# A change to a kernel

A Trainium2 kernel in Tile. Each change is traced through the code before it is run; then its result is given, and at the end why.

## The inputs

From the reference program:

~~~python
D_MODEL = 1024
BATCH = 1
SEQ = 128
DEPTH = 1
DEC_BATCH = 1
DEC_SEQ = 512
PAST_LEN = 256
GRID_W = 64
D_MIX = D_MODEL
D_RWKV = D_MIX // 2
HEAD_A = 64
N_HEADS_A = D_RWKV // HEAD_A
D_FNET = D_MIX // 4
N_FNET_GROUPS = 4
FNET_GW = D_FNET // N_FNET_GROUPS
D_POOL = D_MIX - D_RWKV - D_FNET
POOL_WINDOWS = (2, 4, 8, 16)
POOL_GW = D_POOL // len(POOL_WINDOWS)
DECAY_LORA = 64
AAA_LORA = 64
GATE_LORA = 128
N_DIR = 2
D_FF = 4 * D_MODEL
RMS_EPS = 1e-6
GN_EPS = 64e-5
R_OFF = 0
K_OFF = R_OFF + D_RWKV
V_OFF = K_OFF + D_RWKV
WD_OFF = V_OFF + D_RWKV
AD_OFF = WD_OFF + N_DIR * DECAY_LORA
GD_OFF = AD_OFF + N_DIR * AAA_LORA
SHIFT_END = GD_OFF + GATE_LORA
F_OFF = SHIFT_END
P_OFF = F_OFF + D_FNET
D_IN = P_OFF + D_POOL
kernel_name = "hybrid_rwkv7_fnet_pool_prefix_dit_step"
F32 = jnp.float32
_drawn_inputs = setup_inputs
def setup_inputs(seed: int = 0) -> dict:
    key = jax.random.key(seed)
    ks = jax.random.split(key, 32)
    nrm = lambda k, shape, s: jax.random.normal(k, shape, F32) * s
    D = D_MODEL
    return {
        "x_prompt": nrm(ks[0], (BATCH, SEQ, D), 1.0),
        "x_sample": nrm(ks[1], (DEC_BATCH, DEC_SEQ, D), 1.0),
        "state_wkv": nrm(ks[2], (DEC_BATCH, DEPTH, N_DIR, N_HEADS_A, HEAD_A, HEAD_A), 0.5),
        "c": nrm(ks[3], (DEC_BATCH, D), 1.0),
        "c_ctx": nrm(ks[4], (D,), 1.0),
        "w_ada": nrm(ks[5], (DEPTH, D, 6 * D), 0.5 * D ** -0.5),
        "b_ada": nrm(ks[6], (DEPTH, 6 * D), 0.02),
        "norm1_g": 1.0 + nrm(ks[7], (DEPTH, D), 0.05),
        "w_in": nrm(ks[8], (DEPTH, D, D_IN), D ** -0.5),
        "mu_shift": jax.random.uniform(ks[9], (DEPTH, SHIFT_END), F32),
        "w0": jax.random.uniform(ks[10], (DEPTH, N_DIR, D_RWKV), F32, -6.0, -1.0),
        "w_up": nrm(ks[11], (DEPTH, N_DIR, DECAY_LORA, D_RWKV), 0.1 * DECAY_LORA ** -0.5),
        "a0": nrm(ks[12], (DEPTH, N_DIR, D_RWKV), 0.1),
        "a_up": nrm(ks[13], (DEPTH, N_DIR, AAA_LORA, D_RWKV), 0.1 * AAA_LORA ** -0.5),
        "g_up": nrm(ks[14], (DEPTH, GATE_LORA, D_RWKV), GATE_LORA ** -0.5),
        "k_k": 0.85 + nrm(ks[15], (DEPTH, D_RWKV), 0.05),
        "k_a": 1.0 + nrm(ks[16], (DEPTH, D_RWKV), 0.05),
        "r_k": nrm(ks[17], (DEPTH, N_HEADS_A, HEAD_A), 0.1),
        "ln_x_w": 1.0 + nrm(ks[18], (DEPTH, D_RWKV), 0.05),
        "ln_x_b": nrm(ks[19], (DEPTH, D_RWKV), 0.02),
        "w_fnet": nrm(ks[20], (DEPTH, N_FNET_GROUPS, FNET_GW, FNET_GW), FNET_GW ** -0.5),
        "w_pool": nrm(ks[21], (DEPTH, len(POOL_WINDOWS), POOL_GW, POOL_GW), POOL_GW ** -0.5),
        "pool_scale": 1.0 + nrm(ks[22], (DEPTH, D_POOL), 0.05),
        "w_out": nrm(ks[23], (DEPTH, D_MIX, D), D_MIX ** -0.5),
        "norm2_g": 1.0 + nrm(ks[24], (DEPTH, D), 0.05),
        "w_ff1": nrm(ks[25], (DEPTH, D, D_FF), D ** -0.5),
        "w_ff2": nrm(ks[26], (DEPTH, D_FF, D), D_FF ** -0.5),
        "final_norm_g": 1.0 + nrm(ks[27], (D,), 0.05),
    }
def setup_inputs(seed=0):
    import zlib
    import numpy as np
    out = dict(_drawn_inputs(seed))
    spreads = {}
    factors = {'state_wkv': 6.341,
     'w_up': 6.604,
     'ln_x_w': 8.0,
     'ln_x_b': 48.388,
     'pool_scale': 8.0,
     'norm2_g': 4.065}
    for name, (base, spread) in spreads.items():
        noise = np.random.default_rng([zlib.crc32(name.encode()), seed]).standard_normal(out[name].shape)
        drawn = base * np.exp(spread * noise) if base else spread * noise
        out[name] = __import__('jax').numpy.asarray(drawn.astype(out[name].dtype))
    for name, factor in factors.items():
        out[name] = (out[name] * factor).astype(out[name].dtype)
    return out
~~~

## The kernel

This version passes the check below. Parts that the changes do not touch are left out, as marked.

~~~python
import itertools
import math
from contextlib import ExitStack
from types import SimpleNamespace
import numpy as np
import concourse.bass as bass
import concourse.bacc as bacc
import concourse.tile as tile
from concourse import mybir
from concourse.bass_utils import run_bass_kernel_spmd
F32 = mybir.dt.float32
F32R = mybir.dt.float32r
# ... lines 13 to 16 left out
P = 128
D = 1024
KB = 8
NP_ = 128
NS = 512
NT = NP_ + NS
# ... lines 23 to 25 left out
NJ = 4
# ... lines 27 to 51 left out
AH = 2
SLT = 1000000000
# ... lines 54 to 56 left out
EWO = 0
EPL = 1
# ... lines 59 to 70 left out
URG = 0.4
RB = 2
# ... lines 73 to 75 left out
MR = 0.15
# ... lines 77 to 81 left out
GE = 200.0
SCHED = ("BL", "BP", "MR", "GAP", "DGAP", "EPS", "DN", "LA", "UG", "URG", "BE", "GE", "SLT", "NB", "BN", "PB")
STAGES = [{"BL": 500.0, "LA": 2, "BP": 6000.0, "GE": 100.0}, {"BE": 200.0, "MR": 0, "GE": 200.0}, {"BP": 4000.0, "NB": 4, "EPS": 50.0}, {"UG": 4}]
LATS = dict(PP=0.0, PV=197.0, PS=197.0, PG=197.0, VP=110.0, VV=125.0, VS=130.0, VG=155.0, SP=100.0, SV=130.0, SS=60.0, SG=130.0,
            GP=80.0, GV=70.0, GS=70.0, GG=110.0)
SL = 0.5
WB = 3
NPAD = 1
FPO = 3
TA = 4
SR = 0.5
PR = 0.7
LA = 1
LT = 4
PW = 4
DB = 0.0
DC = 0.5
RS = 1024.0
NOUT = 2
AHEAD = 4
OPQ = 3
FWB = 5
ENGS = (mybir.EngineType.PE, mybir.EngineType.DVE, mybir.EngineType.Activation, mybir.EngineType.Pool)
LEVELS = (1, 2, 4, 8, 16, 32)
GROUPS = (((0, 1), (2, 3, 4, 5), (6, 7, 8, 9)), ((0, 1), (6, 7, 8, 9), (2, 3, 4, 5)))
PV = {}
_n = 0
for _name, _k in (("b_ada", 48), ("norm1_g", 8), ("mu_shift", 15), ("w0", 8), ("a0", 8), ("k_k", 4), ("k_a", 4),
                  ("r_k", 4), ("ln_x_w", 4), ("ln_x_b", 4), ("pool_scale", 2), ("norm2_g", 8)):
    PV[_name] = _n
    _n += _k
NPV = _n
def constants():
    f = np.float32
    c = {}
# ... lines 117 to 121 left out
    for i, m in enumerate(LEVELS):
        same = (s // (2 * m)) == (t // (2 * m))
# ... lines 124 to 132 left out
    def dft(n, scale):
        a = 2 * np.pi * ((np.arange(n)[:, None] * np.arange(n)[None, :]) % n) / n
        return np.cos(a) * scale, np.sin(a) * scale
# ... lines 136 to 153 left out
class Clock:
# ... lines 155 to 159 left out
    def __init__(self):
        self.free = dict.fromkeys("PVSGD", 0.0)
        self.done, self.used, self.slots = {}, {}, {}
        self.end = 0.0
    def cost(self, e, name, out, a, k):
# ... lines 165 to 174 left out
        if k.get("op") == ALU.pow:
# ... lines 176 to 178 left out
        if e == "V" and name in ("tensor_scalar", "scalar_tensor_tensor") and a[0].space != PSUM and len(a) < 4:
            return 68.0 + 0.52 * n
        if e == "G" and name != "tensor_tensor":
            return 160.0 + 0.83 * n
        return self.FIXED[e] + self.RATE[e] * n
    def tile(self, x):
        t = x.tensor
        n = t.name
        if n not in self.done:
            self.done[n] = self.used[n] = 0.0, "P"
            m = getattr(t, "tag_meta", None)
            if m is not None:
                q = self.slots.setdefault(t.cap_key, [])
                q.append(n)
                b = t.bufs or m.bufs
                if len(q) > b:
                    self.done[n] = self.used[q[-1 - b]]
        return n
    def note(self, e, name, out, a, k):
        rd = [self.tile(x) for x in list(a) + list(k.values()) if hasattr(x, "tensor")]
        outs = [self.tile(x) for x in (out, k.get("accum_out")) if x is not None]
        at = self.free["S" if e == "A" else e]
        for n in rd + outs:
            t, src = self.done[n]
            at = max(at, t + LATS.get(src + e, 100.0))
# ... lines 204 to 212 left out
        for n in outs:
            self.done[n] = t, e
        for n in rd + outs:
            self.used[n] = max(self.used[n], (t, e))
        if e not in "AD":
            self.end = max(self.end, t)
        return at, t
class Timed:
    def __init__(self, clock, key, eng):
        self.clock, self.key, self.eng = clock, key, eng
    def __getattr__(self, name):
        fn = getattr(self.eng, name)
        key = dict(S="A").get(self.key, "D") if name == "dma_start" else self.key
# ... lines 226 to 229 left out
class Task:
    def __init__(self, gen, clock, ready=0.0, **kw):
        self.gen, self.clock, self.ready, self.state = gen, clock, ready, None
        self.__dict__.update(kw)
    def step(self):
        c = self.clock
        c.end = self.ready
        self.state = next(self.gen, "end")
        self.ready = c.end + RD
        if isinstance(self.state, (int, float)):
            self.ready += self.state
        elif hasattr(self.state, "tensor"):
            self.ready = c.done[self.state.tensor.name][0] + RD
        return self.state != "end"
def build(nc, tc, T):
    es = ExitStack()
    DRAM = bass.MemoryType.DRAM
    clock = Clock()
    V = Timed(clock, "V", nc.vector)
    S = Timed(clock, "S", nc.scalar)
    G = Timed(clock, "G", nc.gpsimd)
    PE = Timed(clock, "P", nc.tensor)
    dma = Timed(clock, "D", nc.sync).dma_start
    mm = PE.matmul
    def pin(start):
        prev = {}
        for i in nc.cur_bb.bb.instructions[start:]:
            if i.engine in ENGS:
                if i.engine in prev:
                    tc.add_manual_dep(i, prev[i.engine], mybir.DependencyInfo(mybir.DependencyClass.NoSync, mybir.DependencyReason.DATA),
                                      reason="program order")
                prev[i.engine] = i.name
    cp = es.enter_context(tc.tile_pool(name="cp", bufs=1))
    wp = es.enter_context(tc.tile_pool(name="wp", bufs=WB))
    dp = es.enter_context(tc.tile_pool(name="dp", bufs=1, space=DRAM))
    psb = es.enter_context(tc.tile_pool(name="psb", bufs=8, space=PSUM))
    def pm():
        return psb.tile([P, 512], F32, tag="b", name="pb")
    ident = cp.tile([P, P], F32, name="ident")
    dma(ident[:], T["ident"])
    ccr = wp.tile([P, 4, P], F32, tag="raw", name="ccr", bufs=RB)[0:16, 0, :]
    dma(ccr, T["cc"])
    prr = wp.tile([P, 4, P], F32, tag="raw", name="prr", bufs=RB)[0:NPV, 0, :]
    dma(prr, T["params"])
    w_in = T["w_in"].rearrange("(kb p) n -> p kb n", p=P)
    w_out = T["w_out"].rearrange("(kb p) n -> p kb n", p=P)
    w_ff1 = T["w_ff1"].rearrange("(kb p) n -> p kb n", p=P)
    w_ff2 = T["w_ff2"].rearrange("(q kb p) n -> q p kb n", kb=KB, p=P)
    split_copy = [None]
    def order_after(i, before):
        tc.add_manual_dep(i, before.name, mybir.DependencyInfo(mybir.DependencyClass.NoSync, mybir.DependencyReason.DATA), reason="program order")
    def wsplit(src, c0, hf, lo_eng, raw=None, to=None):
        r = raw
        if r is None:
            r = wp.tile([P, 4, P], F32, tag="raw", name="raw", bufs=RB)
            dma(r[:], src[:, 4 * hf:4 * hf + 4, c0:c0 + P])
        hi, lo = to or [wp.tile([P, 4, P], F32R, tag=n, name=n) for n in ("whi", "wlo")]
        split_copy[0] = S.copy(hi[:], r[:]).ins
        lo_eng.tensor_tensor(lo[:], r[:], hi[:].bitcast(F32), op=ALU.subtract)
        return hi, lo
    def gemm_steps(pss, w, a, kb, first, last, extra=0):
        hi, lo = w
        ah, al = a
        k4 = kb % 4
        cols = (slice(0, HB), slice(HB, NT + extra))
        for h, cs in enumerate(cols):
            n = cs.stop - cs.start
            mm(pss[h][:, :n], hi[:, k4, :], ah[:, kb, cs], start=first, stop=False)
            yield
            mm(pss[h][:, :n], hi[:, k4, :], al[:, kb, cs], start=False, stop=False)
            yield
        for h, cs in enumerate(cols):
            mm(pss[h][:, :cs.stop - cs.start], lo[:, k4, :], ah[:, kb, cs], start=False, stop=last)
            if h == 0:
                yield
    def gemm_kb(*args):
        for _ in gemm_steps(*args):
            pass
    def gemm(src, c0, a, lo_eng, halves=(0, 1), extra=0):
        pss = [pm(), pm()]
        for n, hf in enumerate(halves):
            w = wsplit(src, c0, hf, lo_eng)
            for i in range(4):
                gemm_kb(pss, w, a, 4 * hf + i, n == 0 and i == 0, n == len(halves) - 1 and i == 3, extra)
        return pss
# ... lines 315 to 323 left out
    S.activation(sgm[:], cc[:], AF.Tanh, scale=0.5)
    V.tensor_scalar(sgm[:], sgm[:], 0.5, 0.5, op0=ALU.mult, op1=ALU.add)
    sil = cp.tile([P, KB, 32], F32, name="sil")
# ... lines 327 to 335 left out
    def ada_steps(ks, slots, nk, ahead, queue=None):
        todo = [(k, h, k2) for k in ks for h in range(2) for k2 in range(KB // nk)]
        place = {}
        def load(n):
            if queue is None and n < len(todo):
                k, h, k2 = todo[n]
                pool, tag, bufs = slots[n % len(slots)]
                place[n] = pool.tile([P, nk, 512], F32, tag=tag, name="wa", bufs=bufs)
                c0 = k * D + 512 * h
                dma(place[n][:], T["w_ada"][nk * k2 * P:nk * (k2 + 1) * P, c0:c0 + 512].rearrange("(a p) n -> p a n", p=P))
        for n in range(ahead):
            load(n)
        for n, (k, h, k2) in enumerate(todo):
            load(n + ahead)
            r = place.pop(n) if queue is None else queue.pop(0)
            yield r[:]
            if k2 == 0:
                ps = pm()
            for i in range(nk):
                kb = nk * k2 + i
                q = 32 * (kb % 4)
                mm(ps[q:q + 32, :], sil[:, kb, :], r[:, i, :], start=(kb < 4), stop=(kb >= 4), tile_position=(0, q))
            if k2 < KB // nk - 1:
                continue
            asb = wp.tile([P, 512], F32, tag="raw", name="asb", bufs=RB)
            V.tensor_copy(asb[:], ps[:])
            yield asb[:]
            ps2 = pm()
            for i in range(4):
                PE.transpose(ps2[:, i * P:(i + 1) * P], asb[:, i * P:(i + 1) * P], ident[:])
            ms = mod[:, 8 * k + 4 * h:8 * k + 4 * h + 4, :]
            V.tensor_reduce(ms, ps2[:].rearrange("p (n q c) -> p n c q", n=4, q=4)[:, :, 0:2, :], axis=mybir.AxisListType.X, op=ALU.add)
            V.tensor_tensor(ms, ms, pv("b_ada", 8 * k + 4 * h, 4).unsqueeze(2).broadcast_to([P, 4, 2]), op=ALU.add)
            yield
    def ada_load(pool, k, h, k2, tag):
        r = pool.tile([P, 2, 512], F32, tag=tag, name="wa")
        dma(r[:], T["w_ada"][2 * k2 * P:2 * (k2 + 1) * P, k * D + 512 * h:k * D + 512 * h + 512].rearrange("(a p) n -> p a n", p=P))
# ... lines 373 to 376 left out
    gs2 = cp.tile([P, 8, 2], F32, name="gs2")
# ... lines 378 to 380 left out
    SEG = ((0, slice(0, NP_)), (1, slice(NP_, NT)))
    HALF = [slice(h * HB, (h + 1) * HB) for h in range(2)]
    PCS = (slice(0, 512), slice(512, NT))
    mcs = ExitStack()
    mc = mcs.enter_context(tc.tile_pool(name="mc", bufs=1))
# ... lines 386 to 400 left out
    ap_ = acs.enter_context(tc.tile_pool(name="ap", bufs=1, side="right"))
    hh = ap_.tile([P, KB, NT + 2], F32R, name="hhi")
    hl = ap_.tile([P, KB, NT + 2], F32R, name="hlo")
    act1 = (hh, hl)
    pads = [ap_.tile([P, NT + 4], F32, name=f"pad{i}") for i in range(NPAD)]
    xin = [T["x_prompt"]] + [T["x_sample"][i * P:(i + 1) * P] for i in range(4)]
# ... lines 407 to 424 left out
    ycd = [dp.tile([P, NT], F32, name=f"ycd{i}") for i in range(8)]
    ukd = [[dp.tile([P, NT], F32, name=f"ukd{j}{i}") for i in range(3)] for j in range(NJ)]
    npad = [0]
    def evac(pss, pp, o=0, b=None):
        for (to, ps, cs, i) in ((0, 0, slice(0, NP_), 0), (NP_, 0, slice(NP_, HB), 1), (HB, 1, slice(0, HB), 1)):
# ... lines 430 to 432 left out
        if id(pss) not in biases:
# ... lines 434 to 447 left out
    def proj(pool, pss, mi, out, b=None):
        pp = padded(pool)
        evac(pss, pp, b=b)
# ... lines 451 to 464 left out
        at = clock.done[ps.tensor.name][0] + 197.0
# ... lines 466 to 472 left out
        for cs in PCS:
# ... lines 474 to 478 left out
    def fnet(fp):
# ... lines 480 to 499 left out
        def load(t):
            dss.append(fp.tile([P, 2 * H1], F32, tag="ds", name="ds", bufs=2))
            S.dma_start(dss[-1][:], T["dft_s"][t * P:(t + 1) * P, :])
# ... lines 503 to 537 left out
    def pool_mix(fp):
# ... lines 539 to 550 left out
        for pb in range(2):
# ... lines 552 to 556 left out
            def doubling(shape, n, src, sl, tag):
# ... lines 558 to 565 left out
                lo, hi = 0, n + 2 * hw
                prev, w = cur, 1
                while w < wmax:
                    prev, cur = cur, new()
                    l, r = (1, 0) if w == 1 else (w // 2, w // 2)
                    lo, hi = lo + l, hi - r
# ... lines 572 to 610 left out
        for cs in PCS:
# ... lines 612 to 617 left out
    def first():
        with tc.tile_pool(name="pq", bufs=1) as pq:
# ... lines 620 to 622 left out
            xt, wa, ws = [], [], {}
            atags = [f"wa{i % 4}" for i in range(8)] + ["x1", "x2", "x3", "x4", "wa0", "wa1", "wa2", "wa3"]
            def wload(b, hf):
                ws[b, hf] = wp.tile([P, 4, P], F32, tag="raw", name="raw", bufs=RB) if b >= NRAW else pq.tile([P, 4, P], F32, name=f"w{b}{hf}") if b < 3 else w3[:, hf]
                dma(ws[b, hf][:], w_in[:, 4 * hf:4 * hf + 4, early[b][0]:early[b][0] + P])
            def load(n=4):
                for _ in range(n):
                    wa.append(ada_load(pq, *todo.pop(0), atags.pop(0)))
# ... lines 631 to 653 left out
            ada = ada_steps((1, 0), None, 2, 0, wa)
# ... lines 655 to 657 left out
            ada = itertools.chain(ada, itertools.repeat("end"))
# ... lines 659 to 674 left out
            def scale(t, st):
# ... lines 676 to 709 left out
                asb = wp.tile([P, 512], F32, tag="raw", name="asb", bufs=RB)
# ... lines 711 to 738 left out
            order = [(0, 0), (1, 0), (2, 0), (0, 1), (1, 1), (2, 1), (3, 0), (3, 1), (4, 0), (4, 1)]
# ... lines 740 to 812 left out
    def begin(j, c=None):
# ... lines 814 to 826 left out
        sq = tmp("sq")
# ... lines 828 to 831 left out
        for cs, ps in rr:
# ... lines 833 to 864 left out
    ctx, slots, tokens = {}, [], []
    aux, preps, side, slow, slow2, gemms = queues = [[] for _ in range(6)]
    then = []
    late = {}
    def task(gen, ready=None, **kw):
        return Task(gen, clock, clock.end if ready is None else ready, **kw)
# ... lines 871 to 878 left out
    def in_rest():
# ... lines 880 to 882 left out
        loads = [(b[2], hf) for b in blocks for hf in range(2)]
        def load():
            if loads:
                c0, hf = loads.pop(0)
                return wsplit(w_in, c0, hf, G if EWI else V)
        w = load()
        for j, i, off, mi in blocks:
            pss = [pm(), pm()]
            for hf in range(2):
                for k4 in range(4):
                    if k4 == 1:
                        w2 = load()
# ... lines 895 to 898 left out
                w = w2
                if hf == 0:
                    yield w[1]
            while aux:
# ... lines 903 to 909 left out
            else:
# ... lines 911 to 913 left out
                def finish(j=j, i=i, mi=mi, pp=pp, u=u):
# ... lines 915 to 918 left out
                    if j == -1:
                        S.activation(sg[:], sg[:], AF.Tanh, scale=0.5)
                        V.tensor_scalar(sg[:], sg[:], 0.5, 0.5, op0=ALU.mult, op1=ALU.add)
                        late["sg"] = True
# ... lines 923 to 925 left out
                    if i == 2:
                        ready.add(j)
            aux.append(task(finish()))
            yield
    ready = {0}
    def prep(c, d, g, pool, out):
# ... lines 932 to 939 left out
        cs = slice(c0 * C, c0 * C + w)
        def gtmp(tag, bufs=1):
# ... lines 942 to 948 left out
        t0 = gtmp("t0")
        S.activation(t0, ps[:, 0:w], AF.Tanh, scale=0.5, bias=hw0[:, 4 * d + j:4 * d + j + 1])
# ... lines 951 to 954 left out
        S.activation(ta, ps[:, 0:w], AF.Tanh, scale=0.5, bias=hw0[:, 8 + 4 * d + j:8 + 4 * d + j + 1])
        if EPT:
            G.tensor_scalar(t0, t0, -0.5 * DECAY, -0.5 * DECAY, op0=ALU.mult, op1=ALU.add)
        else:
            V.tensor_scalar(t0, t0, -0.5 * DECAY, -0.5 * DECAY, op0=ALU.mult, op1=ALU.add)
        L = gtmp("t1")
        if d == 0:
            V.tensor_tensor_scan(L, rmask[:, 0:w], t0, 0.0, op0=ALU.mult, op1=ALU.add)
        else:
            V.tensor_tensor_scan(L[:, ::-1], rmask[:, 0:w], t0[:, ::-1], 0.0, op0=ALU.mult, op1=ALU.add)
# ... lines 965 to 968 left out
        if EKD:
            S.activation(kd, ta, AF.Identity, scale=hka[:, j:j + 1], bias=oka[:, j:j + 1])
# ... lines 971 to 974 left out
        IP = gtmp("t0")
        S.activation(IP, L, AF.Exp, scale=-1.0)
# ... lines 977 to 1001 left out
    def group(c, d, g, pool, own, pc, AR, BK):
# ... lines 1003 to 1009 left out
        cs = slice(c0 * C, c0 * C + w)
# ... lines 1011 to 1065 left out
        for li in range(1, len(LEVELS)):
# ... lines 1067 to 1076 left out
            if not last:
# ... lines 1078 to 1080 left out
                for i, R in enumerate(HR):
# ... lines 1082 to 1142 left out
        for ii, l in enumerate(range(n) if d == 0 else range(n - 1, -1, -1)):
            x = c[d]["x"]
            if not (g == 2 and ii == n - 1):
# ... lines 1146 to 1150 left out
                S.activation(xn[HR[1], 1, :], ps[HR[1], 0:C], AF.Copy, scale=pc[HR[1], l:l + 1])
# ... lines 1152 to 1155 left out
        if g == 0:
# ... lines 1157 to 1161 left out
            S.copy(so[:], ps[:, 0:C])
            dma(T["out_state"][d, P * j:P * j + P, :], so[:])
        y = c["y"]
        if c0 not in c["ydone"]:
            c["ydone"].add(c0)
            S.copy(y[:, cs], psy[:, 0:w])
        else:
            V.tensor_tensor(y[:, cs], psy[:, 0:w], y[:, cs], op=ALU.add)
    def post(c):
        j, y = c["j"], c["y"]
        pss = mm2(bones[:], y)
        yield
        for cs, ps in pss:
            V.scalar_tensor_tensor(y[:, cs], ps, -1.0 / C, y[:, cs], op0=ALU.mult, op1=ALU.add)
        yield
        sq = tmp("sq")
        S.activation(sq, y[:], AF.Square)
# ... lines 1179 to 1181 left out
        pss = yield from rsq_bcast(sq, ALU.mult, 1.0 / C, ALU.add, 64e-5)
        for cs, ps in pss:
            V.scalar_tensor_tensor(y[:, cs], y[:, cs], pv("ln_x_w", j), ps, op0=ALU.mult, op1=ALU.mult)
        bo = tmp("sq")
        pss = mm2(bones[:], kds)
        yield
        for cs, ps in pss:
            V.tensor_tensor(bo[:, cs], ps, c["v"][:, cs], op=ALU.mult)
        V.scalar_tensor_tensor(y[:], y[:], pv("ln_x_b", j), bo, op0=ALU.add, op1=ALU.add)
        while "sg" not in late:
            yield
        pss = mm2(gup[:, P * j:P * j + P], sg)
        yield
# ... lines 1195 to 1201 stand in the diff
        todo, left, active, prepared, begun = list(todo), {}, [], [], {0}
        chained = [0.0, 0.0]
        for j, g, d in todo:
            left[j] = left.get(j, 0) + 1
        spent = [0.0]
        used = [0.0, 0.0]
        late_g = False
        turn = 0
        t0 = max(clock.free.values())
        clock.free = dict.fromkeys(clock.free, t0)
        def one_prep(j, g, d):
            tok = tokens.pop(0)
            out = []
            yield from prep(ctx[j], d, g, tok, out)
            prepared.append((j, g, d, tok, out[0], clock.end))
        def gemm_step():
            t = clock.free["P"]
            n = next((n for n, x in enumerate(gemms) if hasattr(x.state, "tensor") and x.state.tensor.name.startswith("asb")), None)
            if n is None:
                n = next((n for n, x in enumerate(gemms) if x.ready <= t + 200.0), 0)
            if not gemms[n].step():
                gemms.pop(n)
            spent[0] += clock.free["P"] - t
        while todo or active or prepared or preps:
            q_ = stages[min(3, (total - len(todo)) // 6)]
            now = clock.free["P"]
            while todo and not preps and tokens and len(prepared) < q_.LA and todo[0][0] in ctx:
                j = todo[0][0]
                preps.append(task(one_prep(*todo.pop(0)), ctx[j]["at"]))
            for j in range(1, NJ):
                if j not in begun and j in ready and (j == 1 or j - 2 in done):
                    begun.add(j)
                    side.append(task(begin(j), now))
            while prepared and slots and len(active) < NW and "vt" in ctx[prepared[0][0]]:
                j, g, d, tok, ops, at = prepared.pop(0)
                sl = slots.pop(0)
                if fills:
                    fills.pop(0)()
                active.append(task(group(ctx[j], d, g, *sl, *ops), at, slot=sl, j=j, d=d, tok=tok))
            if then and all(t.state == "end" for t in tail) and not aux:
                then.pop(0)()
            urgent = [q for q in (side, aux) if q and not any(x[0] in ctx for x in todo) and todo]
            for n in range(q_.NB):
                now = clock.free["P"]
                busy = max(clock.free["V"], clock.free["S"])
                if preps and preps[0].ready <= now + q_.BE and busy <= now + (q_.BP if not prepared else q_.BL):
                    step(preps)
                    if not q_.PB:
                        break
                    continue
                if busy > now + (q_.BP if urgent else q_.BL if not n else q_.BN):
                    break
                turn += 1
                for q in (aux, side, slow, slow2) if turn % 2 else (aux, side, slow2, slow):
                    if q and q[0].ready <= now + q_.BE:
                        step(q)
                        break
                else:
                    break
            now = clock.free["P"]
            able = [a for n, a in enumerate(active) if not (a.state == "chain" and any(b.d == a.d for b in active[:n]))]
            for a in able:
                if a.state == "chain":
                    a.ready = max(a.ready, chained[a.d])
            ahead = sum(1 for x in todo if x[0] in ctx) + len(preps) + len(prepared)
            nxt = [x[0] for x in todo if x[0] not in ctx]
            was, late_g = late_g, bool(nxt) and nxt[0] not in ready and ahead <= q_.UG
            if late_g and not was:
                used = [0.0, 0.0]
            if gemms and (late_g and used[0] < q_.URG * used[1] or spent[0] < q_.MR * (now - t0)):
                t = clock.free["P"]
                gemm_step()
                used[0] += clock.free["P"] - t
                used[1] += clock.free["P"] - t
                continue
            if not able:
                live = [q for q in queues if q]
                if live:
                    q = min(live, key=lambda q: max(q[0].ready, now))
                    step(q)
                continue
            a = min(able, key=lambda a: max(a.ready, now + q_.EPS))
            gap = a.ready - now
            if gap > q_.GAP and gemms and min(x.ready for x in gemms) <= now + q_.GE:
                gemm_step()
                continue
            if gap > q_.DGAP:
                mm(pm()[:, 0:q_.DN], lm2[:, 0:P], lm2[:, 0:q_.DN], start=True, stop=True)
                if gap > 2 * q_.DGAP:
                    continue
            inner = a.state
            t = clock.free["P"]
            a.step()
            used[1] += clock.free["P"] - t
            if a.state == "chain":
                tokens.append(a.tok)
                slots.append(a.slot)
            if inner == "chain" or getattr(a, "inchain", False):
                a.inchain = True
                chained[a.d] = a.ready
            if a.state == "end":
                active.remove(a)
                left[a.j] -= 1
                if left[a.j] == 0:
                    def close(j=a.j):
                        yield from post(ctx[j])
                        done.add(j)
                    side.append(task(close()))
        while any(queues):
# ... lines 1311 to 1313 left out
    done = set()
    gemms.append(task(in_rest()))
    tail[0] = gemms[0]
    first()
    def open_slots(pool, n, tag, ptok, ntok):
        slots.extend((pool, x) for x in make_sets(pool, n, tag))
        tokens.extend([ptok] * ntok)
    pA = mcs.enter_context(tc.tile_pool(name="pA", bufs=3))
    open_slots(pA, 3, "a", mcs.enter_context(tc.tile_pool(name="qA", bufs=TA)), TA)
    def side_pool(name, fn):
        with tc.tile_pool(name=name, bufs=1, side="right") as fp:
            yield from fn(fp)
    def gated(out, ps, h, k, b, in1):
        if h == 0:
            V.scalar_tensor_tensor(out[:, 0:NP_], ps[:, 0:NP_], mcol(k, b, 0), in1[:, 0:NP_], op0=ALU.mult, op1=ALU.add)
# ... lines 1329 to 1386 stand in the diff
                yield x[:]
                ps = pm()
                for i in range(4):
# ... lines 1390 to 1401 stand in the diff
        tail[1] = task(pool_mix(fp2))
        slow.append(tail[0])
        slow2.append(tail[1])
    fps = ExitStack()
    def third():
        fps.close()
        slow.append(task(prepare_out()))
    if PIN:
        pin(0)
    start = len(nc.cur_bb.bb.instructions)
    then.extend([second, third])
    run_groups([(j, g, d) for j in range(NJ) for g in range(3) for d in range(2)])
    pin(start)
    gscale(gs2, 4, "norm2_g")
# ... lines 1416 to 1421 stand in the diff
    h2l = fo.tile([P, KB, NT + 2], F32R, name="h2l")
    rs = fo.tile([P, NT], F32, name="rs")
    ones = fo.tile([P, 1], F32, name="ones")
    G.memset(ones[:], 1.0)
    sh2 = mod[:, 24:32, :]
# ... lines 1427 to 1463 stand in the diff
        st = mo.tile([P, 10], F32, name="st2")
        V.tensor_scalar(st[:, 0:5], ps[:, 0:5], 1.0 / D, 1e-6, op0=ALU.mult, op1=ALU.add)
        G.tensor_tensor(st[:, 5:10], st[:, 0:5], half[:, 0:5], op=ALU.pow)
        ahead.append(gemm(w_ff1, P, (h2h, h2l), G, extra=2))
        A = mo.tile([P, 5, P], F32, name="rsb")
        V.tensor_copy(A[:], st[:, 5:10].unsqueeze(2).broadcast_to([P, 5, P]))
        for cs in PCS:
            ps = pm()
            for t in range(cs.start // P, cs.stop // P):
                PE.transpose(ps[:, t * P - cs.start:(t + 1) * P - cs.start], A[:, t, :], ident[:])
            S.copy(rs[:, cs], ps[:, 0:cs.stop - cs.start])
    ffp = es2.enter_context(tc.tile_pool(name="ffp", bufs=1, side="right"))
    fb = es2.enter_context(tc.tile_pool(name="fb", bufs=1, side="right"))
# ... lines 1477 to 1479 left out
    def operands(hp, kb):
        h2 = hp.tile([P, 2, NT], F32, tag="h2", name="h2")
        for k in range(2):
            b = kb + 4 * k
            V.tensor_tensor(h2[:, k, :], x1[:, b, :], rs[:], op=ALU.mult)
            yield
            for i, cs in SEG:
                S.activation(h2[:, k, cs], h2[:, k, cs], AF.Identity, scale=gs2[:, b, i:i + 1], bias=mod[:, 24 + b, i:i + 1])
# ... lines 1488 to 1492 left out
        for n, ((hi, lo), v) in enumerate(vals):
            yield
            S.copy(hi[:, kb, :], v)
            for m, i, x, y in sums:
                if m == n + 1:
                    V.tensor_tensor(t[:, i, :], x, y, op=ALU.subtract)
                    yield
            if low:
                low.pop()()
            low.append(lambda lo=lo, hi=hi, v=v: V.tensor_tensor(lo[:, kb, :], v, hi[:, kb, :].bitcast(F32), op=ALU.subtract))
        yield
        low.pop()()
        yield
    def stream(todo):
        halves = [(src, c0, hf, a, extra) for src, c0, a, extra in todo for hf in range(2)]
        ws = []
        for n in range(3):
            ws.append(wsplit(*halves[n][:3], G))
            yield
        for n, (src, c0, hf, a, extra) in enumerate(halves):
            if hf == 0:
                pss = [pm(), pm()]
            for i in range(4):
                gemm_kb(pss, ws[n], a, 4 * hf + i, hf + i == 0, hf == 1 and i == 3, extra)
            yield pss if hf else None
            if 3 <= n + 2 < len(halves):
                ws.append(wsplit(*halves[n + 2][:3], G))
    def stage(fw, pairs):
        todo = [(p, x) for p in pairs for x in ("11", "12", "s2", "s3", "s1", "s4", "22")]
        raws, sums, ready_w = {}, {}, []
        def load(p):
            if p in pairs:
                raws[p] = []
                for k in range(2):
                    r = fw.tile([P, 4, 2, P], F32, tag="rw", name="rw", bufs=4)
                    dma(r[:], w_ff1[:, 4 * k:4 * k + 4, 2 * p * P:2 * (p + 1) * P].rearrange("p k (f c) -> p k f c", f=2))
                    raws[p].append(r)
# ... lines 1530 to 1534 left out
        def prepare_sum(n):
# ... lines 1536 to 1538 left out
            if x == "11":
                load(p + 1)
            a11, a12, a21, a22 = blocks(p)
            if x == "s2":
                wsum(p, "s1", a21, a22, ALU.add)
                wsum(p, "s2", sums[p, "s1"][:], a11, ALU.subtract)
            elif x == "s3":
                wsum(p, "s3", a11, a21, ALU.subtract)
            elif x == "s4":
                wsum(p, "s4", a12, sums[p, "s2"][:], ALU.subtract)
        def prepare_hi(n):
# ... lines 1550 to 1553 left out
            hi = fw.tile([P, 4, P], F32R, tag="fhi", name="fhi", bufs=6)
            lo = fw.tile([P, 4, P], F32R, tag="flo", name="flo", bufs=6)
            S.copy(hi[:], w)
            if x[0] != "s":
                G.tensor_tensor(lo[:], w, hi[:].bitcast(F32), op=ALU.subtract)
            ready_w.append((hi, lo, w))
        def prepare_lo(n):
            if n < len(todo) and todo[n][1][0] == "s":
                hi, lo, w = ready_w[n - done_w[0]]
                V.tensor_tensor(lo[:], w, hi[:].bitcast(F32), op=ALU.subtract)
# ... lines 1564 to 1568 left out
        def square(f, h, p, ps):
            b = (2 * p + f) % KB
            S.activation(ps, ps, AF.Relu)
            S.activation(ps, ps, AF.Square)
            last[0] = S.copy(fh[:, b, HALF[h]], ps).ins
            later.append(lambda: V.tensor_tensor(fl[:, b, HALF[h]], ps, fh[:, b, HALF[h]].bitcast(F32), op=ALU.subtract))
        later = []
        def leave(p, x, ps):
            if x == "11":
                S.copy(new("p1"), ps)
# ... lines 1579 to 1592 left out
            else:
                V.tensor_tensor(ps, us["u3"][:], ps, op=ALU.subtract)
                square(1, 0, p, ps)
        rhs = {"11": B11, "12": B21, "s2": T2, "s3": T3, "s1": T1, "s4": B22, "22": T4}
        load(pairs[0])
# ... lines 1598 to 1605 left out
        for n, (p, x) in enumerate(todo):
            w, v = ready_w.pop(0), rhs[x]
# ... lines 1608 to 1625 left out
            if x == "22" and p % 4 == 3:
                while later:
                    later.pop(0)()
                leave(*out)
                out = None
                while later:
                    later.pop(0)()
                yield
    def first_square(pss, b):
# ... lines 1635 to 1638 left out
        for h, i, cs in ((0, 0, slice(0, NP_)), (0, 1, slice(NP_, HB)), (1, 1, slice(0, HB))):
            S.activation(pss[h][:, cs], pss[h][:, cs], AF.Relu, bias=sb[:, i:i + 1])
        for h in range(2):
            S.activation(pss[h][:, 0:HB], pss[h][:, 0:HB], AF.Square)
            S.copy(fh[:, b, HALF[h]], pss[h][:, 0:HB])
        yield
        for h in range(2):
            V.tensor_tensor(fl[:, b, HALF[h]], pss[h][:, 0:HB], fh[:, b, HALF[h]].bitcast(F32), op=ALU.subtract)
    def add_out(pss, b):
        for h in range(2):
            gated(x1[:, b, :], pss[h], h, 5, b, x1[:, b, :])
    seconds = {}
    def second(q):
        return [(w_ff2[q], c * P, (fh, fl), 0) for c in range(KB)]
# ... lines 1653 to 1657 left out
    fh = ffp.tile([P, KB, NT], F32R, tag="fh", name="fh")
    fl = ffp.tile([P, KB, NT], F32R, tag="fl", name="fl")
    hp = es3.enter_context(tc.tile_pool(name="hp", bufs=1))
    made = itertools.chain(*[operands(hp, kb) for kb in range(4)])
    left = []
    for b, pss in enumerate(ahead):
        left.append(first_square(pss, b))
    b = len(ahead)
    seconds[0] = stream([(w_ff1, c * P, (h2h, h2l), 2) for c in range(b, KB)] + second(0))
    for _ in range(3):
        next(seconds[0])
    while b < KB:
        pss = next(seconds[0])
        for f in list(left):
            if next(f, "end") == "end":
# ... lines 1673 to 1676 left out
        for _ in range(OPQ):
            next(made, None)
    for q in range(4):
        if q:
            fh = ffp.tile([P, KB, NT], F32R, tag="fh", name="fh")
            fl = ffp.tile([P, KB, NT], F32R, tag="fl", name="fl")
# ... lines 1683 to 1687 left out
        for pss in seconds[q]:
            for f in left:
                for _ in f:
# ... lines 1691 to 1698 left out
            if q == 0:
                for _ in range(OPQ):
                    next(made, None)
            if q == 0 and b == FWB and pss:
                for _ in made:
                    pass
                es3.close()
                fw = es3.enter_context(tc.tile_pool(name="fw", bufs=1))
# ... lines 1707 to 1710 left out
    es3.close()
    with tc.tile_pool(name="op", bufs=2) as op:
        gf = op.tile([P, D], F32, name="gf", bufs=1)
        dma(gf[:], T["final_g"].broadcast_to([P, D]))
        outs = [T["y_prompt"]] + [T["y_sample"][i * P:(i + 1) * P] for i in range(4)]
        parts = {}
        def part(t, q):
            if q == 0:
                parts[t] = [op.tile([P, 4], F32, tag="st3", name="st3", bufs=5)]
            ps = pm()
            for i in range(4):
                PE.transpose(ps[:, i * P:(i + 1) * P], x1[:, 4 * q + i, t * P:(t + 1) * P], ident[:])
            junk = op.tile([P, 512], F32, tag="junk", name="junk", bufs=1)
            S.activation(junk[:], ps[:], AF.Square, accum_out=parts[t][0][:, q:q + 1])
            parts[t].append(ps)
        def stats(t):
            st = parts[t][0]
# ... lines 1728 to 1730 left out
        def norm_out(t):
            st, *pss = parts.pop(t)
            o = op.tile([P, D], F32, tag="o", name="o", bufs=2)
            for q in range(2):
                qs = slice(q * 512, (q + 1) * 512)
                V.scalar_tensor_tensor(o[:, qs], pss[q][:], st[:, 3:4], gf[:, qs], op0=ALU.mult, op1=ALU.mult)
                if t > 2:
                    dma(outs[t][:, qs], o[:, qs])
            if t <= 2:
                dma(outs[t], o[:])
        old = [x[:].rearrange("p a b -> p (a b)")[:, 512 * i:512 * i + 512].rearrange("p (a b) -> p a b", a=4) for o in ops for x in o for i in range(2)]
        ws = {}
        for lo, hi in ((0, 384), (384, NT)):
            order = [(b, kb) for b in range(KB) for kb in range(KB)]
            if lo == 0:
                order[7:16] = [(1, kb) for kb in range(7)] + [(0, 7), (1, 7)]
            banks = {}
            for b, kb in order:
                if lo == 0 and kb % 4 == 0:
                    n = 2 * b + kb // 4
                    raw = None
                    if n >= WB:
                        raw = op.tile([P, 4, P], F32, tag="raw", name="raw", bufs=4)
                        dma(raw[:], w_ff2[3][:, kb:kb + 4, b * P:(b + 1) * P])
                    ws[b, kb // 4] = wsplit(w_ff2[3], b * P, kb // 4, V if WB <= n < WB + 5 else G, raw, to=None if n < WB else old[2 * (n - WB):2 * (n - WB) + 2])
                    if n >= WB:
                        order_after(split_copy[0], last[0])
                if kb == 0:
                    banks[b] = pm()[:, 0:hi - lo]
# ... lines 1760 to 1800 left out
def kernel(**inputs):
    arrays = layout(inputs)
    nc = bacc.Bacc("TRN2", target_bir_lowering=False, num_devices=1, dynamic_dma_scratch_size=1024)
    T = {}
    for k, v in arrays.items():
        T[k] = nc.dram_tensor(k, v.shape, mybir.dt.from_np(v.dtype), kind="ExternalInput").ap()
    for k, s in OUTS.items():
        T[k] = nc.dram_tensor(k, s, F32, kind="ExternalOutput").ap()
# ... lines 1809 to 1813 left out
~~~

## The check

Each version is built for the chip and then run in the instruction-level simulator with its race detector on. The run must end, and the outputs must be finite and agree with the reference within bounds. A version can fail by a data race, a semaphore race, a deadlock, NaN or inf, wrong values, a read of memory that it has not written, or a refusal by the build. The simulator fills memory that was never written with NaN and refuses most reads of bytes that still belong to an earlier tile. Tile gives a tile its slot at its first write; tiles of one tag take their slots in the order in which the code first writes them, while other ready work may be reordered; a deadlock over slots is found when the kernel is built.

## Change 1, to the kernel above

~~~diff
--- before.py
+++ after.py
@@ -1195,7 +1195,12 @@
         for cs, ps in pss:
             V.tensor_tensor(y[:, cs], ps, y[:, cs], op=ALU.mult)
         yield
-        S.dma_start(ycd[j][:], y[:])
+        if j < NJ - 1:
+            S.dma_start(ycd[j][:], y[:])
+        else:
+            mh, ml = late["y3"]
+            S.copy(mh[:, 0, :], y[:])
+            V.tensor_tensor(ml[:, 0, :], y[:], mh[:, 0, :].bitcast(F32), op=ALU.subtract)
     def run_groups(todo):
         stages = [SimpleNamespace(**{**{k: globals()[k] for k in SCHED}, **x}) for x in STAGES]
         total = len(todo)
@@ -1329,58 +1334,63 @@
             V.scalar_tensor_tensor(out[:, NP_:HB], ps[:, NP_:HB], mcol(k, b, 1), in1[:, NP_:HB], op0=ALU.mult, op1=ALU.add)
         else:
             V.scalar_tensor_tensor(out[:, HB:NT], ps[:, 0:HB], mcol(k, b, 1), in1[:, HB:NT], op0=ALU.mult, op1=ALU.add)
-    def out_first():
-        parts = [(b, k) for b in range(KB) for k in range(2)]
-        def load(n):
-            if n < len(parts):
-                b, k = parts[n]
-                if k == 0:
-                    return wsplit(w_out, b * P, 1, G if EWO else V)
+    def out_part(r0, nk, m):
+        def load(b):
+            if b < KB:
                 r = wp.tile([P, 4, P], F32, tag="raw", name="raw", bufs=RB)
-                dma(r[:, 0:NOUT], w_out[:, 0:NOUT, b * P:(b + 1) * P])
+                dma(r[:, 0:nk], w_out[:, r0:r0 + nk, b * P:(b + 1) * P])
                 hi, lo = [wp.tile([P, 4, P], F32R, tag=n, name=n) for n in ("whi", "wlo")]
-                S.copy(hi[:, 0:NOUT], r[:, 0:NOUT])
-                (G if EWO else V).tensor_tensor(lo[:, 0:NOUT], r[:, 0:NOUT], hi[:, 0:NOUT].bitcast(F32), op=ALU.subtract)
+                S.copy(hi[:, 0:nk], r[:, 0:nk])
+                (G if EWO else V).tensor_tensor(lo[:, 0:nk], r[:, 0:nk], hi[:, 0:nk].bitcast(F32), op=ALU.subtract)
                 return hi, lo
         w = load(0)
-        for n, (b, k) in enumerate(parts):
-            if k == 0:
-                pss = [pm(), pm()]
-            mh, ml = late["m"][k]
-            for k4 in range(NOUT if k else 4):
+        for b in range(KB):
+            pss = [pm(), pm()]
+            for k4 in range(nk):
                 if k4 == 1:
-                    w2 = load(n + 1)
-                for _ in gemm_steps(pss, w, (mh, ml), k4, k == 0 and k4 == 0, k == 1 and k4 == NOUT - 1):
+                    w2 = load(b + 1)
+                for _ in gemm_steps(pss, w, m, k4, k4 == 0, k4 == nk - 1):
                     yield w[1]
                 yield w[1]
             w = w2
-            if k:
-                for h in range(2):
-                    gated(late["x1"][:, b, :], pss[h], h, 2, b, late["x1"][:, b, :])
-    es2 = ExitStack()
+            for h in range(2):
+                gated(late["x1"][:, b, :], pss[h], h, 2, b, late["x1"][:, b, :])
+    def out_last():
+        late["w"] = []
+        for n in range(2):
+            r = wp.tile([P, 4, P], F32, tag="raw", name="raw", bufs=RB)
+            dma(r[:], w_out[:, 3, 512 * n:512 * (n + 1)].rearrange("p (b c) -> p b c", c=P))
+            yield r[:]
+            late["w"].append(wsplit(None, 0, 0, V, r, [wp.tile([P, 4, P], F32R, tag="whi", name="whi"),
+                                                       aw[0].tile([P, 4, P], F32R, tag="wa", name="w3l", bufs=AH)]))
+            yield
+    ra, aw = [], []
+    def mixed(n):
+        return [ra[0].tile([P, 4, NT], F32R, tag="m" + x, name="m" + x)[:, 0:n, :] for x in "hl"]
     def prepare_out():
         rx = es2.enter_context(tc.tile_pool(name="rx", bufs=1, side="right"))
-        ra = mcs.enter_context(tc.tile_pool(name="ra", bufs=1, side="right"))
+        ra.append(es3.enter_context(tc.tile_pool(name="ra", bufs=1, side="right")))
         x1 = late["x1"] = rx.tile([P, KB, NT], F32, name="x1")
-        late["m"] = [[ra.tile([P, n, NT], F32R, name=f"m{n}{x}") for x in "hl"] for n in (4, NOUT)]
-        order = [(0, kb, 4 + kb) for kb in range(4)] + [(1, kb, kb) for kb in range(NOUT)]
-        loads = [ycd[c][:] for _, _, c in order] + [x[:, 512 * q:512 * q + 512] for x in xin for q in range(2)]
+        late["y3"] = [ra[0].tile([P, 1, NT], F32R, name=f"y3{x}") for x in "hl"]
         place = []
-        def load():
+        def load(loads):
             if loads:
                 src = loads.pop(0)
-                place.append(ra.tile([P, NT], F32, tag="xq", name="xq", bufs=2))
+                place.append(ra[0].tile([P, NT], F32, tag="xq", name="xq", bufs=2))
                 S.dma_start(place[-1][:, 0:src.shape[1]], src)
-        load()
-        load()
-        for m, kb, _ in order:
-            mh, ml = late["m"][m]
-            yc = place.pop(0)[:, 0:NT]
-            yield yc
-            S.copy(mh[:, kb, :], yc)
-            (G if EPL else V).tensor_tensor(ml[:, kb, :], yc, mh[:, kb, :].bitcast(F32), op=ALU.subtract)
-            yield
-            load()
+        def take(m, n, loads):
+            for kb in range(n):
+                yc = place.pop(0)[:]
+                yield yc
+                S.copy(m[0][:, kb, :], yc)
+                (G if EPL else V).tensor_tensor(m[1][:, kb, :], yc, m[0][:, kb, :].bitcast(F32), op=ALU.subtract)
+                yield
+                load(loads)
+        loads = [ycd[c][:] for c in range(4, 8)] + [x[:, 512 * q:512 * q + 512] for x in xin for q in range(2)]
+        load(loads)
+        load(loads)
+        m = mixed(4)
+        yield from take(m, 4, loads)
         for t in range(5):
             for q in range(2):
                 x = place.pop(0)
@@ -1390,12 +1400,26 @@
                     PE.transpose(ps[:, i * P:(i + 1) * P], x[:, i * P:(i + 1) * P], ident[:])
                 yield
                 S.copy(x1[:, 4 * q:4 * q + 4, t * P:(t + 1) * P], ps[:].rearrange("p (a b) -> p a b", a=4))
-                load()
-        gemms.insert(0, task(out_first()))
+                load(loads)
+        for r0, nk in ((4, 4), (0, 3)):
+            if r0 == 0:
+                while 2 not in done:
+                    yield 1000
+                loads = [ycd[c][:] for c in range(3)]
+                load(loads)
+                load(loads)
+                m = mixed(3)
+                yield from take(m, 3, loads)
+            part = task(out_part(r0, nk, m))
+            gemms.insert(0, part)
+            while part.state != "end":
+                yield 500
+        yield from out_last()
+    es2, es3 = ExitStack(), ExitStack()
     def second():
         acs.close()
-        aw = es2.enter_context(tc.tile_pool(name="aw", bufs=1, side="right"))
-        gemms.append(task(ada_steps((2, 4, 3, 5), [(aw, "wa", AH)], 1, AH)))
+        aw.append(es2.enter_context(tc.tile_pool(name="aw", bufs=1, side="right")))
+        gemms.append(task(ada_steps((2, 4, 3, 5), [(aw[0], "wa", AH)], 1, AH)))
         fp = fps.enter_context(tc.tile_pool(name="fp", bufs=1, side="right"))
         fp2 = fps.enter_context(tc.tile_pool(name="fp2", bufs=1, side="right"))
         tail[0] = task(fnet(fp))
@@ -1416,6 +1440,7 @@
     mcs.close()
     x1 = late["x1"]
     QW = 4 * HB
+    es4 = es3
     es3 = ExitStack()
     fo = es3.enter_context(tc.tile_pool(name="fo", bufs=1))
     h2h = fo.tile([P, KB, NT + 2], F32R, name="h2h")
@@ -1427,37 +1452,32 @@
     S.copy(h2h[:, :, NT:NT + 2], sh2)
     V.tensor_tensor(h2l[:, :, NT:NT + 2], sh2, h2h[:, :, NT:NT + 2].bitcast(F32), op=ALU.subtract)
     with tc.tile_pool(name="mo", bufs=1) as mo:
-        mh = mo.tile([P, 4, NT], F32R, name="mh2")
-        ml = mo.tile([P, 4, NT], F32R, name="ml2")
-        NR = 4 - NOUT
-        for kb in range(NR):
-            yc = mo.tile([P, NT], F32, tag="yc", name="yc2", bufs=4)
-            dma(yc[:], ycd[NOUT + kb][:])
-            S.copy(mh[:, kb, :], yc[:])
-            V.tensor_tensor(ml[:, kb, :], yc[:], mh[:, kb, :].bitcast(F32), op=ALU.subtract)
         ssq = mo.tile([P, NT], F32, name="ssq")
-        for b in range(KB):
-            r = wp.tile([P, 4, P], F32, tag="raw", name="raw", bufs=RB)
-            dma(r[:, 0:NR], w_out[:, NOUT:4, b * P:(b + 1) * P])
-            whi, wlo = [wp.tile([P, 4, P], F32R, tag=n, name=n) for n in ("whi", "wlo")]
-            S.copy(whi[:, 0:NR], r[:, 0:NR])
-            G.tensor_tensor(wlo[:, 0:NR], r[:, 0:NR], whi[:, 0:NR].bitcast(F32), op=ALU.subtract)
-            pss = [pm(), pm()]
-            for kb in range(NR):
-                gemm_kb(pss, (whi, wlo), (mh, ml), kb, kb == 0, kb == NR - 1)
-            xb = x1[:, b, :]
-            for h in range(2):
-                gated(xb, pss[h], h, 2, b, xb)
-            for i, cs in SEG:
-                S.activation(h2h[:, b, cs], xb[:, cs], AF.Copy, scale=gs2[:, b, i:i + 1])
-                V.scalar_tensor_tensor(h2l[:, b, cs], xb[:, cs], gs2[:, b, i:i + 1], h2h[:, b, cs].bitcast(F32), op0=ALU.mult, op1=ALU.subtract)
-            if b == 0:
-                S.activation(ssq[:], xb, AF.Square)
-            else:
-                sq = mo.tile([P, NT], F32, tag="sq", name="sq", bufs=2)
-                S.activation(sq[:], xb, AF.Square)
-                G.tensor_tensor(ssq[:], ssq[:], sq[:], op=ALU.add)
-        ahead = [gemm(w_ff1, 0, (h2h, h2l), G, extra=2)]
+        wf = [wsplit(w_ff1, 0, 0, G)]
+        pf = [pm(), pm()]
+        for b in range(KB + 1):
+            if b < KB:
+                pss = [pm(), pm()]
+                whi, wlo = [x[:, b % 4:b % 4 + 1, :] for x in late["w"][b // 4]]
+                gemm_kb(pss, (whi, wlo), late["y3"], 0, True, True)
+                xb = x1[:, b, :]
+                for h in range(2):
+                    gated(xb, pss[h], h, 2, b, xb)
+                for i, cs in SEG:
+                    S.activation(h2h[:, b, cs], xb[:, cs], AF.Copy, scale=gs2[:, b, i:i + 1])
+                    V.scalar_tensor_tensor(h2l[:, b, cs], xb[:, cs], gs2[:, b, i:i + 1], h2h[:, b, cs].bitcast(F32), op0=ALU.mult, op1=ALU.subtract)
+                if b == 0:
+                    S.activation(ssq[:], xb, AF.Square)
+                else:
+                    sq = mo.tile([P, NT], F32, tag="sq", name="sq", bufs=2)
+                    S.activation(sq[:], xb, AF.Square)
+                    G.tensor_tensor(ssq[:], ssq[:], sq[:], op=ALU.add)
+            if b == 4:
+                wf.append(wsplit(w_ff1, 0, 1, G))
+            if b:
+                gemm_kb(pf, wf[(b - 1) // 4], (h2h, h2l), b - 1, b == 1, b == KB, 2)
+        es4.close()
+        ahead = [pf]
         ps = pm()
         for t in range(5):
             mm(ps[:, t:t + 1], ssq[:, t * P:(t + 1) * P], ones[:], start=True, stop=True)
~~~

### Trace

1. Hunks in order.
- `post`: for j = 3 the DMA to `ycd[3]` becomes a two-part split into `late["y3"]`.
- `out_first` becomes `out_part(r0, nk, m)`, using wp tags raw, whi and wlo.
- New `out_last` fills `late["w"]`: two whi tiles from wp, two `w3l` tiles in aw under tag "wa".
- `prepare_out`: pool ra moves from mcs to the first es3; m tiles have tags "mh"/"ml"; there are two load phases.
- `second`: aw becomes a list. After the groups, `es4 = es3` and a new es3.
- mo phase: row block 3 only, with the first w_ff1 GEMM (`pf`) interleaved; `es4.close()` follows.

2. Does the contraction still cover each row block once? `out_part(4, 4, m)` reads `w_out[:, 4:8]` against `ycd[4..7]`. `out_part(0, 3, m)` reads `w_out[:, 0:3]` against `ycd[0..2]`. `out_last` reads `w_out[:, 3, 512n:512(n+1)]`, split as "(b c)" with c = 128, so tile n holds output blocks 4n to 4n+3. The mo loop takes `x[:, b % 4:b % 4 + 1, :]` of `late["w"][b // 4]`: b=0 is tile 0 block 0, b=5 is tile 1 block 1, b=7 is tile 1 block 3. With kb=0 the GEMM indexes `hi[:, 0, :]` and `ah[:, 0, cs]`, matching y3's shape [P, 1, NT]. Eight blocks, each once; `gated` adds each part times the same gate, so the sum is the same.

3. Load counts. Phase one has 4 `ycd` sources and 10 x pieces, 14 in all. Two initial loads, four in `take` and ten in the transposing loop reach 14, and further calls find an empty list. `place` pops 4 + 10, so it is empty when phase two loads 2, takes 3, and loads the third inside `take`. The xq tag has 2 slots and never more than two live tiles at a load. The x pieces fill 512 columns, and only 512 are read.

4. Who writes `ycd[0..2]` before the read? `while 2 not in done: yield 1000` holds phase two. `close` runs `post` fully and then `done.add(j)`, so the DMA to `ycd[2]` is traced first. For j=1: groups are started in todo order, and `a.state == "chain" and any(b.d == a.d ...)` keeps the earlier one of a direction ahead through its chain; closes enter `side` in FIFO order. So 0 and 1 are recorded before 2. The wait itself moves on: `self.ready += self.state` advances this task by 1000 each time, so other queues are reached. For `part.state != "end"`, the task is in `gemms`, which the groups loop and the no-`able` branch both step. The drain loop's body is left out, but it runs while any queue is non-empty.

5. Is `late["y3"]` present when `post` of j=3 runs its last stage? It is set on the first step of `prepare_out`, appended by `third`. The old body set `late["x1"]` on the same first step. `post(3)` comes only after all six j=3 groups, with several yields before the split. `third` fires from the group loop once fnet and pool_mix end; the exact time depends on left-out lines. Nothing printed places it later than j=3's end, so this stays a small risk.

6. PSUM in mo. `pf` holds two banks from its first write at b=1 on, while each b below 8 takes two more: b=1 has four live, and overlap with the previous pair makes six. Eight exist. If slots rotated strictly, the fourth pair would land on `pf`; but slots come from a free pool, and `ada_steps` already keeps one `ps` open over seven yields among many `pm()` calls. Each `pf` half opens with start only at b == 1 and stops at b == 8. Its banks are its own, so the zero-region clearing that the Trainium skill's PSUM page describes (whole 2 KiB bank by quadrant) cannot strike another group. Half 1 is 320 + 2 = 322 columns, within 512.

7. Data for `pf`. At b, kb = b-1: trip 1 reads `h2h[:, 0]`, written on trip 0; trip 8 reads block 7, written on trip 7. Columns NT to NT+2 are written before mo for all blocks. Weights: `wf[(b - 1) // 4]` needs index 1 at b=5, and it is appended at b=4.

8. whi slots, WB = 3. `late["w"]` holds two from `out_last` on, and `wf[0]` takes the third, freed by the last `out_part` tile. `wf[1]`, at b=4, needs a fourth: tile 0 of `late["w"]` was last read at b=3, earlier in the code, so its slot comes free without waiting on anything later. The following `gemm(w_ff1, P, ...)` finds tiles freed by earlier trips. wlo has only `wf`, with w3l placed elsewhere. No cycle.

9. raw slots, RB = 2. `out_last` holds one over a yield, and `ada_steps` may hold one `asb`. Each asks for another only after its own is consumed, and `out_part` has ended, so two slots suffice with a free pool.

10. Does w3l in tag "wa" starve `ada_steps`? AH = 2, and both w3l tiles live until mo. If ada still had loads to place, its matmuls would wait on slots held until the `mo` loop's matmuls, which come after them in the code: a hang. They are alone there after `in_rest` ends, until part one is inserted, and alone again while phase two waits for j=2 and performs its splits. `out_last` comes after both parts. No printed line enforces ada's end, so the order rests on the clock model; the window is long and the work short (64 matmuls). Left as the main risk. Size: [P, 4, P] and [P, 1, 512] are both 2048 bytes per partition.

11. The gate columns `mcol(2, ...)`: ada does k=2 first, 16 of 64 steps. The first `gated` moves from six k-blocks into `out_first` to four, and preparation loses two splits. Slightly earlier only, so the same window covers it.

12. m tags, one slot each. `mixed(3)` is first written after part one's state is "end", so its readers are all traced; Tile makes the new copy wait on them. Only `[:, 0:3]` is written and read. y3 has its own names, opened before `post(3)` writes.

13. Space. Old ra: 20480 + 10240 + 5120 = 35840 bytes; new: 5120 + 20480 + 5120 = 30720, smaller beside mcs. In mo the old mh2, ml2 and yc took 20480 + 10240 = 30720; they go, and ra (30720) stays on the right instead. The total is equal. ra is last on the right above rx and aw; `es4.close()` frees it before ffp is opened there. `es4 = es3` is taken before the name is rebound, and `prepare_out` ran with the old object.

14. Legality. `y3` copies are ScalarE and VectorE, SBUF to SBUF. `wsplit(None, 0, 0, V, r, [...])` never touches src, since raw is given, and `hi` is written as F32R by the same copy. Dropping the `ycd[3]` DMA leaves no reader: the phases read 0 to 2 and 4 to 7.

15. Weighing: arithmetic, indices, slots, banks and bytes close. The riskiest new access is w3l in "wa" against unfinished ada loads, followed by the time of `third`. Step 10's line `while 2 not in done` gives ada time, and `out_last` stands behind both parts. The forecast is a pass, with a slot deadlock as the leading alternative.

Verdict before the run: it passes the check (chance of passing: 80 in 100).

### Result

The version deadlocked.

~~~text
DeadlockException: Deadlock detected!
Tile wa_9560 (needed by I-9561, InstDMACopy from kernel.py::228) is waiting for a slot of tag 'wa' (without tag= or offset=, a tile's tag is its name) of pool 'aw' (bufs=2); all of that tag's slots are held by w3l_9551, wa_9555.
If the tiles on a line above must be live at the same time, raise bufs= for their tag or give some of them another tag.
  line 1829, in kernel: with tile.TileContext(nc) as tc:
~~~

## Trying a fix

Step 10 names this fault. Of the two `wa` slots (`AH = 2`), `w3l_9551` keeps one until the `mo` loop, and `wa_9555` has the other when `wa_9560` asks, so `ada_steps` still had loads to place. `out_last` needs slots that no later load requests.

~~~diff
--- before.py
+++ after.py
@@ -1363,5 +1363,5 @@
             yield r[:]
             late["w"].append(wsplit(None, 0, 0, V, r, [wp.tile([P, 4, P], F32R, tag="whi", name="whi"),
-                                                       aw[0].tile([P, 4, P], F32R, tag="wa", name="w3l", bufs=AH)]))
+                                                       ra[0].tile([P, 4, P], F32R, tag="xq", name="w3l", bufs=2)]))
             yield
     ra, aw = [], []
~~~

`wa` goes back to `ada_steps` alone. By `out_last` every `xq` tile has been loaded and read in the code, and none is asked for later, so its two slots can hold both `w3l` tiles until `es4.close()`. A slot has 2560 bytes and `w3l` needs 2048, so no space is added. The late ada work remains a risk: the gate columns for `mcol(2, ...)` must still precede part one. A pass is likely. Chance of passing: 77 in 100.

The patched version passed the check.

The pass confirms that `w3l` in `wa` was the fault and that the two `xq` slots are free by `out_last`; the patched version was not run on a chip. The patch cures the fault and gives up no part of the change. Ada may still be unfinished at `out_last`, now harmlessly for `wa`. The pass does not show that any printed wait puts the `mcol(2, ...)` columns before the first `gated`.

## Why change 1 failed

Tiles of one tag share its `bufs` slots until they are released, as the message and the code show; a long-lived tile there takes a slot from the generator that still cycles through the tag. The message does not show what kept `wa_9555` in the other slot from its release. Before the change, in the printed lines, `wa` of `aw` served `ada_steps` alone, each tile was read by that generator's own matmul, and row block 3 was split in the mo loop into wp tiles.

On a chip. The build stops while the instructions are being ordered, so no program exists and nothing reaches a chip.

The trace in hindsight. Step 10 went wrong. It had the right hazard ("If ada still had loads to place ... a hang") and noted "No printed line enforces ada's end", then closed on "the window is long and the work short (64 matmuls)".

The count of 64 matmuls was right, but it left out other work: `ada_steps` also has 8 transposing stages, and it yields at each. While groups are active, `gemm_step` runs under the `URG`, `MR` or gap conditions; with no `able` group the queues are stepped directly. `gemm_step` picks an entry that stands at an `asb` tile if there is one, otherwise the first ready entry of `gemms`, or the first entry if none is ready, and `gemms.insert(0, part)` puts both output parts ahead of ada. Nothing printed gives priority to ada's loads.

Step 15's "`while 2 not in done` gives ada time" is no order: that line waits for the end of `post` for j = 2, not for ada. Its claim that the slots "close" is false for `wa`. Step 11's claim about the gate columns rested on the same window; the patched version passed, but no printed wait proves it.

Step 9 is also loose: it counted the raw slots alone, but the subtraction that consumes `r` in `out_last` writes `w3l`, so in the failing version it also had to wait for a `wa` slot.

To carry over. When a change puts long-lived tiles into a tag that another generator still cycles through, and they can leave it too few slots, look for a line that makes the generator finish first; if only the scheduler's timing separates them, count a slot deadlock as an open risk, or give the tiles slots that no later load requests.
